# Adaptively modulated block with two gated FFNs around an attention mixer

A Trainium2 kernel in raw Bass, and a series of changes to it. Each change is traced through the code, then its result is given.

The kernel runs a gated FFN, a mixer with dilated and forget-gate attention, a second gated FFN and a final norm on 512 tokens of width 1024. The sync engine streams weights into two raw slots, ScalarE and VectorE split each slot into high and low float32r parts (w_hi, w_lo), and TensorE sums three products per block in PSUM banks. During the first FFN, GpSimd loads columns of ada_w into ada_ring, VectorE accumulates them into ada_acc, TensorE sums over partitions into banks[4], and VectorE adds the bias in cols to the result and writes the sum to mod. Explicit semaphores such as split_done, slot_used, ada_step, ada_mm and mod_ready order the engines, and also order dependent instructions within one engine.

## The inputs

The reference program's inputs, by name, type and shape:

~~~text
x: float32 [1, 512, 1024]
c: float32 [1, 1024]
ada_w: float32 [1, 1024, 9216]
ada_b: float32 [1, 9216]
norm_ffn1: float32 [1, 1024]
ffn1_w_gate: float32 [1, 1024, 2816]
ffn1_w_up: float32 [1, 1024, 2816]
ffn1_w_down: float32 [1, 2816, 1024]
norm_mix: float32 [1, 1024]
w_in: float32 [1, 1024, 5896]
forget_bias: float32 [1, 8]
w_branch_a: float32 [1, 256, 1024]
w_branch_b: float32 [1, 512, 1024]
w_out: float32 [1, 1024, 1024]
norm_ffn2: float32 [1, 1024]
ffn2_w_gate: float32 [1, 1024, 2816]
ffn2_w_up: float32 [1, 1024, 2816]
ffn2_w_down: float32 [1, 2816, 1024]
norm_final: float32 [1024]
~~~

## The kernel

This version passes the check below. Parts that the changes do not touch are left out, as marked.

~~~python
from contextlib import ExitStack
import concourse.bass as bass
from concourse import mybir
F32 = mybir.dt.float32
F32R = mybir.dt.float32r
I32 = mybir.dt.int32
ALU = mybir.AluOpType
ACT = mybir.ActivationFunctionType
AX = mybir.AxisListType
P = 128
D = 1024
T = 512
KC = D // P
TB = T // P
DFF = 2816
FB = DFF // P
SC = 256
E_ = 64
NG, GH, FH = 3, 4, 8
DILW, FOXW = NG * GH * E_, FH * E_
DILATION = (1, 4, 16)
EPS = 1e-6
NEG = -1e30
COL_Q, COL_K, COL_V = 0, DILW, 2 * DILW
COL_FQ = 3 * DILW
COL_FK, COL_FV, COL_F = COL_FQ + FOXW, COL_FQ + 2 * FOXW, COL_FQ + 3 * FOXW
COL_GA = COL_F + FH
GU_IT = DFF // SC
DOWN_PARTS = ((0, 8), (8, 8), (16, 6))
N_DOWN = (D // SC) * len(DOWN_PARTS)
N_FFN = 2 * GU_IT + N_DOWN
N_QKV, N_OVER, N_BR, N_OUT = 9, 14, 4, 4
S_MIX = N_FFN
S_OVER = S_MIX + N_QKV
S_BR = S_OVER + N_OVER
S_OUT = S_BR + N_BR
S_FFN2 = S_OUT + N_OUT
N_SLOTS = S_FFN2 + N_FFN
PRO_CHUNKS = 2 * KC
GU_PAIRS, DOWN_PAIRS = 2, 3
PAIR_STEPS = 2 * KC
SLOPE = [2.0 ** (-8.0 * (i + 1) / (NG * GH)) for i in range(NG * GH)]
# ... lines 43 to 58 left out
TILES = attention_tiles()
N_TILES = len(TILES)
LAST_TILE = {}
for _u, _t in enumerate(TILES):
    LAST_TILE[_t[0]] = _u
FIRST_FOX = 2 * GH + 2 * GH
COMB_LN, COMB_EXP = FIRST_FOX + 4, FIRST_FOX + 11
FIN_BANK = (0, 2, 6, 4)
JOBS = {t[0]: (t[1], t[2]) for t in TILES}
def mixer_columns():
    cols_ = [COL_V + SC * g for g in range(NG)]
    for g in range(NG):
        cols_ += [COL_Q + SC * g, COL_K + SC * g]
    for c0 in (COL_FQ, COL_FK, COL_FV):
        cols_ += [c0, c0 + SC]
    return cols_ + [COL_GA + SC * j for j in range(2 * D // SC)]
def key_blocks(group, t):
    if group == 0:
        return [t] if t == 0 else [t - 1, t]
    if group in (1, 2):
        return [t]
    return list(range(t + 1))
def build(nc, x, c, ada_w, ada_b, norm_ffn1, w_gate1, w_up1, w_down1, norm_mix, w_in, forget_bias,
          w_branch_a, w_branch_b, w_out, norm_ffn2, w_gate2, w_up2, w_down2, norm_final, out):
    ctx = ExitStack()
    with ctx:
        def sb(name, shape, dt=F32, where=ctx):
            return where.enter_context(nc.sbuf_tensor(name, shape, dt))
        def sem(name):
            return ctx.enter_context(nc.semaphore(name))
# ... lines 89 to 111 left out
        GAIN = 80
        banks = [ctx.enter_context(nc.psum_tensor(f"bank{i}", [P, T], F32)) for i in range(8)]
# ... lines 114 to 172 left out
        lse_dram = nc.dram_tensor("lse_scratch", [T, GH], F32).ap()
        gw_dram = nc.dram_tensor("gw_scratch", [T, GH], F32).ap()
# ... lines 175 to 181 left out
        hid_hi_ready, hid_ready = sem("hid_hi_ready"), sem("hid_ready")
        x_updated = sem("x_updated")
        sq_ready, stat_done = sem("sq_ready"), sem("stat_done")
        ident_step, const_ready = sem("ident_step"), sem("const_ready")
        rows_landed, fb_landed = sem("rows_landed"), sem("fb_landed")
        x_landed = [sem(f"x_landed{t}") for t in range(TB)]
        rows_turned, cols_ready, cact_ready = sem("rows_turned"), sem("cols_ready"), sem("cact_ready")
        x_turned, ss_ready = sem("x_turned"), sem("ss_ready")
        pro_landed = [sem(f"pro_landed{k}") for k in range(2 * KC)]
        ada_landed = [sem(f"ada_landed{s}") for s in range(2)]
        ada_step = sem("ada_step")
        ada_mm = sem("ada_mm")
        mod_ready = sem("mod_ready")
        coef_ready = sem("coef_ready")
        ss_step, neg_step = sem("ss_step"), sem("neg_step")
        var_ready, std_ready, rstd_step = sem("var_ready"), sem("std_ready"), sem("rstd_step")
        diag_ready, rstd_bc = sem("diag_ready"), sem("rstd_bc")
        t_ready, h32_ready, h_ready = sem("t_ready"), sem("h32_ready"), sem("h_ready")
        qkv_evac = sem("qkv_evac")
# ... lines 201 to 215 left out
        lse_out, lse_in, gw_out, gw_in = sem("lse_out"), sem("lse_in"), sem("gw_out"), sem("gw_in")
        y_turned, y0_ready, ysum_ready = sem("y_turned"), sem("y0_ready"), sem("ysum_ready")
        y_hi_ready, y_ready = sem("y_hi_ready"), sem("y_ready")
        sig_ready, br_ready = sem("sig_ready"), sem("br_ready")
        merge_step, msum_ready, merge_hi, merged = sem("merge_step"), sem("msum_ready"), sem("merge_hi"), sem("merged")
        xg_ready, fin_turned = sem("xg_ready"), sem("fin_turned")
        y_act, y_dve, out_done = sem("y_act"), sem("y_dve"), sem("out_done")
        BANKS = (KC // 2, KC // 2 + 2 * GU_IT)
        FFN_SLOT = (0, S_FFN2)
        N_PAIRS = GU_IT * GU_PAIRS + 2 * DOWN_PAIRS
        assert PRO_CHUNKS + 2 * N_PAIRS == 9 * KC
        def slot_size(n):
            for base in FFN_SLOT:
                if base + 2 * GU_IT <= n < base + N_FFN and (n - base - 2 * GU_IT) % 3 == 2:
                    return DOWN_PARTS[2][1] * SC
            return 6 * SC if S_BR <= n < S_OUT else KC * SC
        def landed(eng, n, loop=0):
            eng.wait_ge(raw_landed[n % 2], 16 * (n // 2 + 1) + loop)
            if S_BR <= n < S_OUT:
                eng.wait_ge(br_b_landed[n % 2], 16 * ((n - S_BR) // 2 + 1))
        block = ctx.enter_context(nc.Block())
        @block.sync
        def _(sp):
            def rows_of(w):
                return w.rearrange("(k p) c -> p k c", p=P)
            def slot_dst(n, nk, at=0):
                return raw[n % 2][:, at:at + nk * SC].rearrange("p (k c) -> p k c", k=nk)
            def load(n, nk, src, loop=0):
                if n >= 2:
                    sp.wait_ge(split_done, n - 1 + loop)
                sp.dma_start(slot_dst(n, nk), src).then_inc(raw_landed[n % 2], 16)
            def gate_up(base, wg, wu, i):
                for j, w in enumerate((wg, wu)):
                    load(base + j, KC, rows_of(w)[:, :, bass.ds(SC * i, SC)], 2 * i)
            def gate_up_from1(wg, wu, i):
                for j, w in enumerate((wg, wu)):
                    load(2 + j, KC, rows_of(w)[:, :, bass.ds(SC * i + SC, SC)], 2 * i)
            def down(base, w, j):
                for s in range(6):
                    k0, nk = DOWN_PARTS[s % 3]
                    load(base + s, nk, rows_of(w)[:, k0:k0 + nk, bass.ds(2 * SC * j + SC * (s // 3), SC)], 6 * j)
            for t in range(TB):
                sp.dma_start(x_nat[:, t, :], x[t * P:(t + 1) * P, :]).then_inc(x_landed[t], 16)
            for j, w in enumerate((w_gate1, w_up1)):
                for k in range(KC):
                    sp.dma_start(ada_pro[j][:, k, :], ada_w[k * P:(k + 1) * P, j * D:(j + 1) * D])\
                      .then_inc(pro_landed[j * KC + k], 16)
                load(j, KC, rows_of(w)[:, :, 0:SC])
            with sp.Fori(0, GU_IT - 1) as i:
                gate_up_from1(w_gate1, w_up1, i)
            with sp.Fori(0, 2) as j:
                down(2 * GU_IT, w_down1, j)
            for m, col in enumerate(mixer_columns()):
                load(S_MIX + m, KC, rows_of(w_in)[:, :, col:col + SC])
                if m == 0:
                    sp.wait_ge(slot_used, N_FFN)
                    sp.dma_start(wf[:, :, :], rows_of(w_in)[:, :, COL_F:COL_F + FH]).then_inc(wf_landed, 16)
            for d2 in range(N_BR):
                n = S_BR + d2
                load(n, 2, rows_of(w_branch_a)[:, :, d2 * SC:(d2 + 1) * SC])
                sp.dma_start(slot_dst(n, 4, at=2 * SC), rows_of(w_branch_b)[:, :, d2 * SC:(d2 + 1) * SC])\
                  .then_inc(br_b_landed[n % 2], 16)
            for d2 in range(N_OUT):
                load(S_OUT + d2, KC, rows_of(w_out)[:, :, d2 * SC:(d2 + 1) * SC])
            with sp.Fori(0, GU_IT) as i:
                gate_up(S_FFN2, w_gate2, w_up2, i)
            with sp.Fori(0, 2) as j:
                down(S_FFN2 + 2 * GU_IT, w_down2, j)
            for t in range(TB):
                sp.wait_ge(y_act, t + 1)
                sp.wait_ge(y_dve, t + 1)
                sp.dma_start(out[t * P:(t + 1) * P, :], y_sb[:, t, :]).then_inc(out_done, 16)
            sp.wait_ge(out_done, 16 * TB)
        @block.gpsimd
        def _(pool):
            pool.memset(ident[:, :], 0.0).then_inc(ident_step, 1)
            pool.memset(ones[:, :], 1.0).then_inc(const_ready, 1)
            pool.wait_ge(ident_step, 1)
            pool.affine_select(out=ident[:, :], in_=ident[:, :], compare_op=ALU.not_equal, fill=1.0,
                               base=0, pattern=[[-1, P]], channel_multiplier=1).then_inc(const_ready, 1)
            def ada_pair(pair, i=0):
                if pair:
                    pool.wait_ge(ada_step, PAIR_STEPS * pair + GU_PAIRS * PAIR_STEPS * i)
                for s in range(2):
                    col = (PRO_CHUNKS + 2 * pair + s) * P + 2 * GU_PAIRS * P * i
                    pool.dma_start(ada_ring[s][:, :, :],
                                   ada_w.rearrange("(k p) c -> p k c", p=P)[:, :, bass.ds(col, P)])\
                        .then_inc(ada_landed[s], 16)
            ada_pair(0)
            with pool.Fori(0, GU_IT) as i:
                for q in range(GU_PAIRS):
                    ada_pair(q + 1, i)
            for pair in range(GU_IT * GU_PAIRS + 1, N_PAIRS):
                ada_pair(pair)
            pool.wait_ge(slot_used, N_FFN)
            pool.iota(i_rel[:, :], pattern=[[-1, 2 * P]], base=P, channel_multiplier=1).then_inc(mask_step, 1)
            pool.memset(m_band[:, :], 0.0).then_inc(mask_step, 1)
            pool.memset(m_causal[:, :], 0.0).then_inc(mask_step, 1)
            pool.memset(nsel[:, :, :], 0.0).then_inc(mask_step, 1)
            pool.wait_ge(mask_step, 4)
            pool.affine_select(out=m_band[:, :], in_=m_band[:, :], compare_op=ALU.is_ge, fill=NEG, base=P,
                               pattern=[[-1, 2 * P]], channel_multiplier=1).then_inc(mask_step, 1)
            pool.wait_ge(mask_step, 5)
            pool.affine_select(out=m_band[:, :], in_=m_band[:, :], compare_op=ALU.is_ge, fill=NEG, base=0,
                               pattern=[[1, 2 * P]], channel_multiplier=-1).then_inc(mask_ready, 1)
            pool.affine_select(out=m_causal[:, :], in_=m_causal[:, :], compare_op=ALU.is_ge, fill=NEG, base=0,
                               pattern=[[-1, P]], channel_multiplier=1).then_inc(mask_ready, 1)
            pool.affine_select(out=nsel[:, :, :], in_=nsel[:, :, :], compare_op=ALU.not_equal, fill=-1.0, base=0,
                               pattern=[[-1, FH], [0, P]], channel_multiplier=1).then_inc(mask_ready, 1)
            pool.wait_ge(comb, 1)
            pool.dma_start(lse_dram.rearrange("(t p) h -> p t h", p=P),
                           lse[:, 0, :].rearrange("p (t h) -> p t h", t=TB)).then_inc(lse_out, 16)
            pool.wait_ge(lse_out, 16)
            pool.dma_start(lse[:, 0, :], lse_dram.rearrange("(i r) h -> i (r h)", r=TB)).then_inc(lse_in, 16)
            pool.wait_ge(comb, 8)
            pool.dma_start(gw_dram.rearrange("(i r) h -> i (r h)", r=TB), gw[:, 0, :]).then_inc(gw_out, 16)
            pool.wait_ge(gw_out, 16)
            pool.dma_start(gw0[:, :].rearrange("p (t h) -> p t h", t=TB),
                           gw_dram.rearrange("(t p) h -> p t h", p=P)).then_inc(gw_in, 16)
        @block.scalar
        def _(act):
            def hi(n, loop=0, loop_landed=0):
                landed(act, n, loop_landed)
                if n >= 2:
                    act.wait_ge(slot_used, n - 1 + loop)
                m = slot_size(n)
                act.activation(w_hi[n % 2][:, 0:m], raw[n % 2][:, 0:m], ACT.Copy).then_inc(split_hi, 1)
            def norm(q, shift_col):
                act.wait_ge(var_ready, q + 1)
                act.activation(std[:, :], var[:, :], ACT.Sqrt).then_inc(std_ready, 1)
                if q == 3:
                    return
                act.wait_ge(coef_ready, 1 if q == 0 else 3)
                for k in range(KC):
                    act.wait_ge(t_ready, KC * q + k + 1)
                    if k >= 2:
                        act.wait_ge(h_ready, KC * q + k - 1)
                    a, b = scale_a[:, q, k:k + 1], mod[:, shift_col + k:shift_col + k + 1]
                    act.activation(tmpB[:, k % 2, :], tmpA[:, k % 2, :], ACT.Identity, bias=b, scale=a)\
                       .then_inc(h32_ready, 1)
                    act.activation(h_hi[:, k, :], tmpA[:, k % 2, :], ACT.Identity, bias=b, scale=a)\
                       .then_inc(h32_ready, 1)
# ... lines 358 to 368 left out
            def ffn_down(fi, j, last=False):
                base, x0 = FFN_SLOT[fi] + 2 * GU_IT, 2 * KC * fi
                for s in range(6):
                    if s % 3 == 2:
                        squares(x0 + 2 * (s // 3), 4 * j, first=s == 2)
                    if not (last and s >= 4):
                        hi(base + s + 2, loop=6 * j, loop_landed=48 * j)
            def squares(x0, loop=0, first=False):
                for dd in range(2):
                    act.wait_ge(x_updated, x0 + dd + 1 + loop)
                    if not first:
                        act.wait_ge(stat_done, x0 + dd - 1 + loop)
                    act.activation(tmpA[:, dd, :], xT[:, bass.ds(x0 % KC + dd + loop, 1), :], ACT.Square)\
                       .then_inc(sq_ready, 1)
            def merge_hi_part(d):
                act.wait_ge(msum_ready, d + 1)
                act.activation(h_hi[:, d, :], tmpB[:, d % 2, :], ACT.Copy).then_inc(merge_hi, 1)
            act.dma_start(rows[0:72, :], ada_b.rearrange("(r p) -> r p", p=P)).then_inc(rows_landed, 16)
# ... lines 387 to 392 left out
            act.wait_ge(cols_ready, 1)
            act.activation(c_act[:, :], cols[:, 72:80], ACT.Silu).then_inc(cact_ready, 1)
            for t in range(TB):
                act.wait_ge(x_landed[t], 16)
# ... lines 397 to 416 left out
            def exp_tile(u):
                job, g, h, subs = TILES[u]
                act.wait_ge(max_ready, u + 1)
                if u >= 2:
                    act.wait_ge(turned, u - 1)
                for n, (t, c0, w) in enumerate(subs):
                    last = act.activation(tmpB[:, u % 2, c0:c0 + w], tmpA[:, u % 2, c0:c0 + w], ACT.Exp,
                                          bias=nmx[:, u % 2, n:n + 1], accum_out=zs[:, g, t, h:h + 1])
                last.then_inc(probs_ready, 1)
            def evac_pT(u):
                _, _, _, subs = TILES[u]
                w = subs[-1][1] + subs[-1][2]
                act.wait_ge(turned, u + 1)
                if u >= 2:
                    act.wait_ge(pv_ready, u - 1)
                act.activation(pT[:, u % 2, 0:w], banks[4 + u % 2][:, 0:w], ACT.Copy).then_inc(pT_ready, 1)
# ... lines 433 to 472 left out
            for d2 in range(N_OUT):
                squares(KC + 2 * d2)
                hi(S_OUT + d2 + 2)
            norm(2, 6 * KC)
            with act.Fori(0, GU_IT) as i:
                ffn_gate_up(1, i, hid2)
            for j in range(2):
                ffn_down(1, j, last=j == 1)
            for k in range(KC):
                act.activation(xT[:, k, :], xT[:, k, :], ACT.Copy, scale=cols[:, GAIN + 3 * KC + k:GAIN + 3 * KC + k + 1])\
                   .then_inc(xg_ready, 1)
            norm(3, None)
            for t in range(TB):
                act.wait_ge(fin_turned, 2 * t + 1)
                act.wait_ge(rstd_step, 4 * 4)
                act.activation(y_sb[:, t, 0:T], banks[FIN_BANK[t]][:, :], ACT.Copy, scale=rstd[:, t:t + 1]).then_inc(y_act, 1)
        @block.vector
        def _(dve):
            def lo(n, loop=0):
                dve.wait_ge(split_hi, n + 1 + loop)
                m = slot_size(n)
                dve.tensor_tensor(w_lo[n % 2][:, 0:m], raw[n % 2][:, 0:m], w_hi[n % 2][:, 0:m].bitcast(F32),
                                  ALU.subtract).then_inc(split_done, 1)
            def norm_stats(q):
                if q == 0:
                    dve.wait_ge(ss_ready, TB)
                else:
                    dve.wait_ge(stat_done, KC * q)
                    dve.tensor_reduce(ss[:, :], banks[5][:, 0:TB * KC].rearrange("p (t c) -> p t c", t=TB), AX.X,
                                      ALU.add).then_inc(ss_step, 1)
                    dve.wait_ge(ss_step, q)
                dve.tensor_scalar(var[:, :], ss[:, :], 1.0 / D, EPS, ALU.mult, ALU.add).then_inc(var_ready, 1)
                dve.wait_ge(std_ready, q + 1)
                dve.reciprocal(r0[:, :], std[:, :]).then_inc(rstd_step, 1)
                dve.wait_ge(rstd_step, 4 * q + 1)
                dve.tensor_tensor(nw[:, :], r0[:, :], r0[:, :], ALU.mult).then_inc(rstd_step, 1)
                dve.wait_ge(rstd_step, 4 * q + 2)
                dve.tensor_tensor(nw[:, :], nw[:, :], var[:, :], ALU.mult).then_inc(rstd_step, 1)
                dve.wait_ge(rstd_step, 4 * q + 3)
                dve.scalar_tensor_tensor(out=rstd[:, :], in0=nw[:, :], scalar=-3.0, in1=r0[:, :], op0=ALU.add,
                                         op1=ALU.mult).then_inc(neg_step, 1)
                dve.wait_ge(neg_step, q + 1)
                dve.tensor_scalar(rstd[:, :], rstd[:, :], -0.5, None, ALU.mult).then_inc(rstd_step, 1)
                dve.wait_ge(rstd_step, 4 * q + 4)
            def norm(q):
                norm_stats(q)
                dve.tensor_tensor(tmpB[:, 0, :].rearrange("p (t n) -> p t n", t=TB),
                                  ident[:, :].unsqueeze(1).broadcast_to([P, TB, P]),
                                  rstd[:, :].unsqueeze(2).broadcast_to([P, TB, P]), ALU.mult).then_inc(diag_ready, 1)
                dve.wait_ge(rstd_bc, q + 1)
                for k in range(KC + 1):
                    if k < KC:
                        if k >= 2:
                            dve.wait_ge(h32_ready, 2 * (KC * q + k - 1))
                        dve.tensor_tensor(tmpA[:, k % 2, :], banks[6][:, :], xT[:, k, :], ALU.mult).then_inc(t_ready, 1)
                    if k >= 1:
                        dve.wait_ge(h32_ready, 2 * (KC * q + k))
                        dve.tensor_tensor(h_lo[:, k - 1, :], tmpB[:, (k - 1) % 2, :], h_hi[:, k - 1, :].bitcast(F32),
                                          ALU.subtract).then_inc(h_ready, 1)
            def ada_pair(q, pair, batch, step, landed_):
                for k in range(KC):
                    for s in range(2):
                        acc, w, ck = ada_acc[2 * q + s], ada_ring[s][:, k, :], c_act[:, k:k + 1]
                        if k == 0:
                            dve.wait_ge(ada_landed[s], landed_)
                            dve.wait_ge(ada_mm, batch + 1)
                            dve.tensor_scalar(acc[:, :], w, ck, None, ALU.mult).then_inc(ada_step, 1)
                        else:
                            dve.wait_ge(ada_step, step + 2 * (k - 1) + s + 1)
                            dve.scalar_tensor_tensor(out=acc[:, :], in0=w, scalar=ck, in1=acc[:, :], op0=ALU.mult,
                                                     op1=ALU.add).then_inc(ada_step, 1)
            def ada_add(batch, col, n):
                dve.wait_ge(ada_mm, batch + 2)
                dve.tensor_tensor(mod[:, bass.ds(col, n)], banks[4][:, 0:n], cols[:, bass.ds(col, n)], ALU.add)\
                   .then_inc(mod_ready, 1)
            def gu(fi, i, hid):
                base, bank0, hid0 = FFN_SLOT[fi], BANKS[fi], 2 * GU_IT * fi
                per = GU_PAIRS * PAIR_STEPS
                if fi == 0:
                    ada_pair(0, 0, i, per * i, 16 * GU_PAIRS * i + 16)
                lo(base + 2, 2 * i)
                if fi == 0:
                    ada_pair(1, 1, i, per * i + PAIR_STEPS, 16 * GU_PAIRS * i + 32)
                for f in range(2):
                    dve.wait_ge(slot_used, base + 2 + 2 * i)
                    dve.wait_ge(bank01_free, bank0 + 1 + f + 2 * i)
                    dve.tensor_tensor(tmpB[:, f, :], banks[2 + f][:, :], tmpA[:, f, :], ALU.mult)\
                       .then_inc(bank23_free, 1)
                for f in range(2):
                    dve.wait_ge(hid_hi_ready, hid0 + 1 + f + 2 * i)
                    dve.tensor_tensor(hid[1][:, 2 * i + f, :], tmpB[:, f, :],
                                      hid[0][:, 2 * i + f, :].bitcast(F32), ALU.subtract).then_inc(hid_ready, 1)
                lo(base + 3, 2 * i)
                if fi == 0:
                    ada_add(i, PRO_CHUNKS + 2 * GU_PAIRS * i, 2 * GU_PAIRS)
            def add_to_x(g, used, x0, bank, loop_used=0, loop_x=0):
                for dd in range(2):
                    dve.wait_ge(slot_used, used + loop_used)
                    blk = bass.ds(x0 % KC + dd + loop_x, 1)
                    dve.scalar_tensor_tensor(out=xT[:, blk, :], in0=banks[bank + dd][:, :].unsqueeze(1),
                                             scalar=gate_c[:, g, blk], in1=xT[:, blk, :],
                                             op0=ALU.mult, op1=ALU.add).then_inc(x_updated, 1)
            def down(fi, j, last=False):
                base, x0 = FFN_SLOT[fi] + 2 * GU_IT, 2 * KC * fi
                done, per = GU_IT * GU_PAIRS, DOWN_PAIRS * PAIR_STEPS
                for s in range(6):
                    if s % 3 == 2:
                        add_to_x(2 * fi, base + s + 1, x0 + 2 * (s // 3), s // 3 * 2, 6 * j, 4 * j)
                    if not (last and s >= 4):
                        lo(base + s + 2, 6 * j)
                    if fi == 0 and s % 2 == 0:
                        q = s // 2
                        ada_pair(q, done + q, GU_IT + j, PAIR_STEPS * (done + q) + per * j,
                                 16 * (done + q + 1) + 16 * DOWN_PAIRS * j)
                if fi == 0:
                    ada_add(GU_IT + j, PRO_CHUNKS + 2 * done + 2 * DOWN_PAIRS * j, 2 * DOWN_PAIRS)
            def coef(q, sem_):
                return dve.scalar_tensor_tensor(out=scale_a[:, q, :], in0=mod[:, (3 * q + 1) * KC:(3 * q + 2) * KC],
                                                scalar=1.0, in1=cols[:, GAIN + KC * q:GAIN + KC * (q + 1)],
                                                op0=ALU.add, op1=ALU.mult)
            def gate(q):
                return dve.tensor_scalar(gate_c[:, q, :], mod[:, (3 * q + 2) * KC:(3 * q + 3) * KC],
                                         1.0 if q == 1 else 0.5, None, ALU.mult)
            dve.wait_ge(rows_turned, 1)
            dve.tensor_copy(cols[:, :], banks[7][:, 0:112]).then_inc(cols_ready, 1)
            for k in range(KC):
                dve.wait_ge(x_turned, k + 1)
                dve.tensor_copy(xT[:, k, :], banks[k % 4][:, :]).then_inc(bank01_free if k % 4 < 2 else bank23_free, 1)
            lo(0)
            dve.wait_ge(ada_mm, 1)
            dve.wait_ge(cols_ready, 1)
            dve.tensor_tensor(mod[:, 0:2 * KC], banks[4][:, 0:2 * KC], cols[:, 0:2 * KC], ALU.add).then_inc(mod_ready, 1)
            dve.wait_ge(mod_ready, 1)
            coef(0, None).then_inc(coef_ready, 1)
            norm(0)
            lo(1)
            with dve.Fori(0, GU_IT) as i:
                gu(0, i, hid1)
            dve.wait_ge(mod_ready, GU_IT + 1)
            gate(0).then_inc(coef_ready, 1)
            dve.wait_ge(coef_ready, 2)
            with dve.Fori(0, 2) as j:
                down(0, j)
            dve.wait_ge(mod_ready, GU_IT + 3)
            gate(1)
            gate(2)
            coef(1, None)
            coef(2, None).then_inc(coef_ready, 1)
            norm(1)
            dve.wait_ge(wf_hi_ready, 1)
            dve.tensor_tensor(wf_lo[:, :, :], wf[:, :, :], wf_hi[:, :, :].bitcast(F32), ALU.subtract).then_inc(wf_ready, 1)
            dve.wait_ge(mask_ready, 3)
            dve.tensor_copy(rel[:, :], i_rel[:, :])
            dve.tensor_scalar(i_and[:, :], i_rel[:, P:2 * P], DILATION[2] // DILATION[1] - 1, None, ALU.bitwise_and)\
               .then_inc(res_ready, 1)
            dve.wait_ge(res_ready, 1)
            dve.scalar_tensor_tensor(out=m_res[:, :], in0=i_and[:, :], scalar=NEG, in1=m_causal[:, :],
                                     op0=ALU.mult, op1=ALU.add).then_inc(res_ready, 1)
            def evac_qkv(m):
                for b in range(2):
# ... lines 633 to 641 left out
                    if g:
                        view = view.rearrange("p (i r) -> p r i", r=TB)
                        dst = dst.rearrange("p (r i) -> p r i", r=TB)
                    dve.tensor_scalar(dst, view, 1.0 if is_k else 0.125, None, ALU.mult).then_inc(qkv_evac, 1)
            for m in range(N_QKV):
                evac_qkv(m)
                lo(S_MIX + 2 + m)
                if m == 1:
                    dve.wait_ge(f_ready, 1)
                    dve.wait_ge(fb_landed, 16)
                    dve.tensor_tensor(ft[0][:, :, :], banks[7][:, 0:TB * FH].rearrange("p (t h) -> p t h", t=TB),
                                      fb_bc[:, :].unsqueeze(1).broadcast_to([P, TB, FH]), ALU.add).then_inc(f_step, 1)
                    dve.wait_ge(f_step, 1)
                    dve.tensor_scalar(ft[2][:, :, :], ft[0][:, :, :], -1.0, None, ALU.mult).then_inc(f_step, 1)
                    dve.wait_ge(f_step, 2)
                    dve.tensor_tensor(ft[1][:, :, :], ft[0][:, :, :], ft[2][:, :, :], ALU.min).then_inc(f_step, 1)
# ... lines 658 to 673 left out
            def alibi_tile(job, g, h):
                slope = -SLOPE[g * GH + h] * (DILATION[1] if g else 1)
                w, mask = (2 * P, m_band[:, :]) if g == 0 else (P, m_causal[:, :] if g == 1 else m_res[:, :])
                r = rel[:, :] if g == 0 else rel[:, P:2 * P]
                dve.scalar_tensor_tensor(out=alibi[:, job % 2, 0:w], in0=r, scalar=slope, in1=mask,
                                         op0=ALU.mult, op1=ALU.add).then_inc(alibi_ready, 1)
                dve.wait_ge(alibi_ready, job + 1)
            def bias_tile(u):
                job, g, h, subs = TILES[u]
                w = subs[-1][1] + subs[-1][2]
                S, B = banks[2 + u % 2], tmpA[:, u % 2, :]
# ... lines 685 to 689 left out
                if g == 0 and subs[0][0] == 0:
                    dve.tensor_tensor(B[:, 0:P], S[:, 0:P], alibi[:, job % 2, P:2 * P], ALU.add)
                    dve.tensor_tensor(B[:, P:w], S[:, P:w], alibi[:, job % 2, :], ALU.add).then_inc(scores_read, 1)
                elif g < 3:
                    n = 2 if g == 0 else TB
                    dve.tensor_tensor(B[:, 0:w].rearrange("p (n c) -> p n c", n=n),
                                      S[:, 0:w].rearrange("p (n c) -> p n c", n=n),
                                      alibi[:, job % 2, 0:w // n].unsqueeze(1).broadcast_to([P, n, w // n]),
                                      ALU.add).then_inc(scores_read, 1)
                else:
                    dve.wait_ge(ck_free, h + 1)
# ... lines 701 to 720 left out
                t0, n = subs[0][0], len(subs)
                dve.tensor_scalar(nmx[:, u % 2, 0:n], mx[:, g, t0:t0 + n, h], -1.0, None, ALU.mult).then_inc(max_ready, 1)
            def finish_job(job):
                g, h = JOBS[job]
                dve.wait_ge(pv_ready, LAST_TILE[job] + 1)
                dve.reciprocal(rz[:, job % 2, :], zs[:, g, :, h]).then_inc(rz_ready, 1)
                dve.wait_ge(rz_ready, job + 1)
                dst = o_dil[:, g, :, h * E_:(h + 1) * E_] if g < 3 else o_fox[:, :, h * E_:(h + 1) * E_]
                dve.tensor_tensor(dst, banks[6 + job % 2][:, 0:TB * E_].rearrange("p (t e) -> p t e", t=TB),
                                  rz[:, job % 2, :].unsqueeze(2).broadcast_to([P, TB, E_]), ALU.mult).then_inc(o_free, 1)
            def evac_over(m, f):
# ... lines 732 to 736 left out
                if m < 2:
                    dve.tensor_scalar(fq[:, 2 * m + f, :], banks[f][:, :], 0.125, None, ALU.mult).then_inc(free, 1)
                elif m < 4:
                    dve.tensor_copy(fk[:, 2 * (m - 2) + f, :], banks[f][:, :]).then_inc(free, 1)
# ... lines 741 to 745 left out
            def per_head(ap):
                return ap.unsqueeze(2).broadcast_to([P, TB * GH, E_])
            def combine(s):
                def tt(out_, a, b, op):
                    dve.tensor_tensor(out_, a, b, op).then_inc(comb, 1)
                    n_comb[0] += 1
                    dve.wait_ge(comb, n_comb[0])
# ... lines 753 to 799 left out
            for fb in range(2):
                dve.wait_ge(y_turned, 2 * fb + 2)
                dve.wait_ge(y0_ready, fb + 1)
                dve.tensor_tensor(tmpB[:, fb, :].rearrange("p (i r) -> p r i", r=TB),
                                  banks[3 + 2 * fb][:, :].rearrange("p (r i) -> p r i", r=TB),
                                  tmpA[:, fb, :].rearrange("p (i r) -> p r i", r=TB), ALU.add).then_inc(ysum_ready, 1)
            for fc in range(4):
                dve.wait_ge(y_hi_ready, fc + 1)
# ... lines 808 to 813 left out
            def merge_lo(d):
                dve.wait_ge(merge_hi, d + 1)
                dve.tensor_tensor(h_lo[:, d, :], tmpB[:, d % 2, :], h_hi[:, d, :].bitcast(F32), ALU.subtract)\
                   .then_inc(merged, 1)
            for d in range(KC):
                b0 = 4 * (d // 2 % 2) + 2 * (d % 2)
                if d % 2 == 0:
                    dve.wait_ge(br_ready, d // 2 + 1)
                else:
                    dve.wait_ge(slot_used, S_BR + d // 2 + 1)
                dve.wait_ge(sig_ready, d + 1)
                if d >= 1:
                    dve.wait_ge(msum_ready, d)
                for x_ in range(2):
                    dve.tensor_tensor(tmpA[:, x_, :], banks[b0 + x_][:, :], gates[:, KC * x_ + d, :], ALU.mult)\
                       .then_inc(merge_step, 1)
                dve.wait_ge(merge_step, 2 * d + 2)
                dve.tensor_tensor(tmpB[:, d % 2, :], tmpA[:, 0, :], tmpA[:, 1, :], ALU.add).then_inc(msum_ready, 1)
                if d >= 1:
                    merge_lo(d - 1)
                if d % 2 == 1:
                    lo(S_BR + d // 2 + 2)
# ... lines 836 to 839 left out
            norm(2)
            with dve.Fori(0, GU_IT) as i:
                gu(1, i, hid2)
            for j in range(2):
# ... lines 844 to 850 left out
        def _(pe):
            def mm3(out_, a, b, first, last):
                pe.matmul(out_, a[0], b[0], start=first, stop=False)
                pe.matmul(out_, a[0], b[1], start=False, stop=False)
                return pe.matmul(out_, a[1], b[0], start=False, stop=last)
            def w_blk(n, k, f, at=0):
                c0 = at + k * SC + f * P
                return w_hi[n % 2][:, c0:c0 + P], w_lo[n % 2][:, c0:c0 + P]
            def h_blk(k, sl=slice(0, T)):
                return h_hi[:, k, sl], h_lo[:, k, sl]
            def gate_up(fi, i):
                base, bank0, q = FFN_SLOT[fi], BANKS[fi], 2 * fi
                for j in range(2):
                    n = base + j
                    pe.wait_ge(split_done, n + 1 + 2 * i)
                    pe.wait_ge(bank23_free if j else bank01_free, bank0 + 2 * i)
                    for k in range(KC):
                        if j == 0:
                            pe.wait_ge(h_ready, KC * q + k + 1)
                        for f in range(2):
                            last = mm3(banks[2 * j + f][:, :], w_blk(n, k, f), h_blk(k), k == 0, k == KC - 1)
                    last.then_inc(slot_used, 1)
                if fi == 0:
                    per = GU_PAIRS * PAIR_STEPS
                    ada_sum(i, per * i + per, 2 * GU_PAIRS)
            def ada_sum(batch, step, n):
                pe.wait_ge(ada_step, step)
                pe.wait_ge(mod_ready, batch + 1)
                for s in range(n):
                    last = pe.matmul(banks[4][:, s:s + 1], ada_acc[s][:, :], ones[:, 0:1], start=True, stop=True)
                last.then_inc(ada_mm, 1)
            def stats(x0, loop=0, loop_col=0):
                for dd in range(2):
                    pe.wait_ge(sq_ready, x0 + dd + 1 + loop)
                    for t in range(TB):
                        last = pe.matmul(banks[5][:, bass.ds(KC * t + x0 % KC + dd + loop_col, 1)],
                                         tmpA[:, dd, t * P:(t + 1) * P], ones[:, 0:1], start=True, stop=True)
                    last.then_inc(stat_done, 1)
            def down(fi, j, hid):
                base, x0, hid0 = FFN_SLOT[fi] + 2 * GU_IT, 2 * KC * fi, 2 * GU_IT * fi
                pe.wait_ge(bank01_free, BANKS[fi] + 2 * GU_IT)
                pe.wait_ge(bank23_free, BANKS[fi] + 2 * GU_IT)
                for s in range(6):
                    n, (k0, nk) = base + s, DOWN_PARTS[s % 3]
                    pe.wait_ge(split_done, n + 1 + 6 * j)
                    pe.wait_ge(hid_ready, hid0 + min(k0 + nk, FB))
                    for k in range(nk):
                        for dd in range(2):
                            last = mm3(banks[2 * (s // 3) + dd][:, :], w_blk(n, k, dd),
                                       (hid[0][:, k0 + k, :], hid[1][:, k0 + k, :]), k0 + k == 0, k0 + k == FB - 1)
                    last.then_inc(slot_used, 1)
                    if s == 3:
                        stats(x0, 4 * j, 4 * j)
                stats(x0 + 2, 4 * j, 4 * j)
                if fi == 0:
                    done, per = GU_IT * GU_PAIRS * PAIR_STEPS, DOWN_PAIRS * PAIR_STEPS
                    ada_sum(GU_IT + j, done + per + per * j, 2 * DOWN_PAIRS)
            def rstd_rows(q):
                pe.wait_ge(diag_ready, q + 1)
                pe.matmul(banks[6][:, :], ones[:, :], tmpB[:, 0, :], start=True, stop=True).then_inc(rstd_bc, 1)
# ... lines 911 to 920 left out
                last.then_inc(x_turned, 1)
            pe.wait_ge(cact_ready, 1)
            for j in range(2):
                for k in range(KC):
                    pe.wait_ge(pro_landed[j * KC + k], 16)
                    for f in range(KC):
                        last = pe.matmul(banks[4][:, j * KC + f:j * KC + f + 1], ada_pro[j][:, k, f * P:(f + 1) * P],
                                         c_act[:, k:k + 1], start=(j == 0 and k == 0 and f == 0), stop=(k == KC - 1),
                                         skip_group_check=True)
            last.then_inc(ada_mm, 1)
            rstd_rows(0)
            with pe.Fori(0, GU_IT) as i:
                gate_up(0, i)
            with pe.Fori(0, 2) as j:
                down(0, j, hid1)
            rstd_rows(1)
            def tokens(g, t):
                return slice(t * P, (t + 1) * P) if g == 0 else slice(t, T, TB)
            for m in range(N_QKV):
# ... lines 940 to 986 left out
            def turn_probs(u):
                _, _, _, subs = TILES[u]
                pe.wait_ge(probs_ready, u + 1)
                if u >= 2:
                    pe.wait_ge(pT_ready, u - 1)
                for c0 in range(0, subs[-1][1] + subs[-1][2], P):
                    last = pe.transpose(banks[4 + u % 2][:, c0:c0 + P], tmpB[:, u % 2, c0:c0 + P], ident[:, :])
                last.then_inc(turned, 1)
# ... lines 995 to 1005 left out
                        v = dv[g][:, b, h * E_:(h + 1) * E_] if g < 3 else fv[:, b, h * E_:(h + 1) * E_]
                        last = pe.matmul(banks[6 + job % 2][:, t * E_:(t + 1) * E_],
                                         pT[:, u % 2, c0 + i_ * P:c0 + (i_ + 1) * P], v,
                                         start=i_ == 0, stop=i_ == len(blocks) - 1)
                last.then_inc(pv_ready, 1)
            pe.wait_ge(qkv_evac, 2 * N_QKV)
            for m in range(N_OVER):
                n = S_OVER + m
                pe.wait_ge(split_done, n + 1)
                steps = []
                for f in range(2):
                    if m in (4, 5):
                        steps += [(f, t, k) for t in (2 * f, 2 * f + 1) for k in range(KC)]
                    else:
                        steps += [(f, None, k) for k in range(KC)]
                third = -(-len(steps) // 3)
                for j in range(3):
                    for f, t, k in steps[j * third:(j + 1) * third]:
                        if k == 0 and (t is None or t % 2 == 0):
                            if m >= 1:
                                pe.wait_ge(p1_free if f else p0_free, m)
                            if f == 0 and 0 <= m - 1 - 4 < FH:
                                pe.wait_ge(ck_free, m - 4)
                        if t is None:
                            last = mm3(banks[f][:, :], w_blk(n, k, f), h_blk(k), k == 0, k == KC - 1)
                        else:
                            last = mm3(banks[f][:, t % 2 * SC:(t % 2 + 1) * SC], h_blk(k, slice(t * P, (t + 1) * P)),
                                       (w_hi[n % 2][:, k * SC:(k + 1) * SC], w_lo[n % 2][:, k * SC:(k + 1) * SC]),
                                       k == 0, k == KC - 1)
                        if k == KC - 1 and t in (None, 1, 3):
                            last.then_inc(slot_used if f else proj_ready, 1)
                    s = 3 * m + j
# ... lines 1038 to 1063 left out
            for d2 in range(N_BR):
                n = S_BR + d2
                pe.wait_ge(split_done, n + 1)
                if d2 >= 2:
                    pe.wait_ge(msum_ready, 2 * (d2 - 1))
                for dd in range(2):
                    b0 = 4 * (d2 % 2) + 2 * dd
# ... lines 1071 to 1103 left out
_INS = ["x", "c", "ada_w", "ada_b", "norm_ffn1", "ffn1_w_gate", "ffn1_w_up", "ffn1_w_down", "norm_mix", "w_in",
        "forget_bias", "w_branch_a", "w_branch_b", "w_out", "norm_ffn2", "ffn2_w_gate", "ffn2_w_up", "ffn2_w_down",
        "norm_final"]
def kernel(**inputs):
# ... lines 1108 to 1113 left out
    for name in _INS:
# ... lines 1115 to 1118 left out
        args.append(nc.dram_tensor(f"in_{name}", a.shape, _mybir.dt.from_np(a.dtype), kind="ExternalInput").ap())
    args.append(nc.dram_tensor("out_y", (T, D), F32, kind="ExternalOutput").ap())
# ... lines 1121 to 1124 left out
~~~

## The check

Each version is built for the chip and then run in the instruction-level simulator with its race detector on. The run must end, and the outputs must be finite and agree with the reference within bounds. A version can fail by a data race (a PSUM bank conflict among them), a semaphore race, a deadlock, NaN or inf, wrong values, a read of memory that it has not written, or a refusal by the build. The simulator fills memory that was never written with NaN and refuses most reads of bytes that still belong to an earlier tile.

## Change 1, to the kernel above

~~~diff
--- before.py
+++ after.py
@@ -613,7 +613,7 @@
             dve.wait_ge(coef_ready, 2)
             with dve.Fori(0, 2) as j:
                 down(0, j)
-            dve.wait_ge(mod_ready, GU_IT + 3)
+            dve.wait_ge(mod_ready, GU_IT + 2)
             gate(1)
             gate(2)
             coef(1, None)
~~~

The change lowers the count of mod_ready for which the vector engine waits before gate(1), gate(2), coef(1) and coef(2), from GU_IT + 3 to GU_IT + 2. Two things are to be checked: whether every column of mod that coef(2) reads is written by that count, and whether the last ada_add of down(0, j) has completed its write to mod before gate(2) reads it.

mod_ready is raised once by the prologue's add, eleven times in gu and twice in down(0, j), 14 in all. Batch i of gu writes four columns of mod from 16 + 4i, so i = 10 writes 56 to 59 at count 12. In down, j = 0 writes 60 to 65 at count 13 and j = 1 writes 66 to 71 at count 14. coef(2) reads columns 56 to 63, and count 13 covers them.

gate(2) reads mod[:, (3 * q + 2) * KC:(3 * q + 3) * KC], columns 64 to 71. Six of these come from the ada_add that closes down with j = 1. GU_IT + 2 is 13, reached one add earlier, and no other wait stands between that last ada_add and gate(2).

The VectorE page of the Trainium skill says program order alone does not make a same-engine read-after-write safe. It also measured that one intervening op, here gate(1), removes the stale read, so the check's rule is what breaks. The read of mod by gate(2) races with the last ada_add's write.

Verdict: it fails with a data race.

Result: the version failed with a data race.

~~~text
RaceCondition: Single-core race (core 0)
READ(mod) without proper synchronization with prior op WRITE(mod) which is DVE instruction #584, but this READ is only synchronized with DVE instructions through #582.
Prior Instruction I-1831 : DVE TensorTensor out=[dt.float32@mod_set:R[DVE_tmp_1838][[72, 128], [1, 6]]] in=[dt.float32@bank4_set:[[512, 128], [1, 6]], dt.float32@cols_set:R[DVE_tmp_1836][[112, 128], [1, 6]]] op=AluOpType.add  update:S[mod_ready]++1
Current Instruction I-1844 : DVE TensorScalarPtr out=[dt.float32@gate_c_set+16:[[24, 128], [1, 8]]] in=[dt.float32@mod_set+64:[[72, 128], [1, 8]], 0.5] op0=AluOpType.mult reverse0=False op1=AluOpType.bypass reverse1=False apply_transpose=False is_tensor_scalar_addr=False is_scalar_tensor_tensor=False is_tensor_tensor_scan=False negate_second_output=False 
~~~

## Change 2, to the kernel above

~~~diff
--- before.py
+++ after.py
@@ -608,7 +608,7 @@
             lo(1)
             with dve.Fori(0, GU_IT) as i:
                 gu(0, i, hid1)
-            dve.wait_ge(mod_ready, GU_IT + 1)
+            dve.wait_ge(mod_ready, GU_IT)
             gate(0).then_inc(coef_ready, 1)
             dve.wait_ge(coef_ready, 2)
             with dve.Fori(0, 2) as j:
~~~

The change lowers the count of mod_ready for which the vector engine waits before gate(0), from GU_IT + 1 to GU_IT. Two things are to be checked: whether the columns 2 * KC to 3 * KC of mod that gate(0) reads are all written by that count, and whether the write of the last ada_add in gu is ordered before every later read of its columns.

gate(0) reads mod columns 2 * KC to 3 * KC, that is 16 to 23. ada_add in gu writes four columns from PRO_CHUNKS + 2 * GU_PAIRS * i: i = 0 gives 16 to 19 and i = 1 gives 20 to 23. The prologue's add takes mod_ready to 1, so these two take it to 2 and 3. Count 11 stands for the prologue and batches 0 to 9, columns 0 to 55, and the eight columns are among them.

The add outside the count is that of i = 10, columns 56 to 59. coef(2) reads 56 to 63 and stands behind dve.wait_ge(mod_ready, GU_IT + 3), which is 14 and includes that add. gate(1) and gate(2) read 40 to 47 and 64 to 71, coef(1) reads 32 to 39, and norm(2, 6 * KC) reads 48 to 55. ScalarE's norm with q of 1 or 2 waits for coef_ready at 3, which coef(2) raises. The adds in down write from 60 on.

On the bank side, ada_sum(GU_IT + j, ...) with j = 0 still waits for mod_ready at 12, so banks[4] is not rewritten before the i = 10 add has read it.

Verdict: it passes the check.

Result: the version passed the check.

## Change 3, to the kernel above

~~~diff
--- before.py
+++ after.py
@@ -535,7 +535,7 @@
                         acc, w, ck = ada_acc[2 * q + s], ada_ring[s][:, k, :], c_act[:, k:k + 1]
                         if k == 0:
                             dve.wait_ge(ada_landed[s], landed_)
-                            dve.wait_ge(ada_mm, batch + 1)
+                            dve.wait_ge(ada_mm, batch)
                             dve.tensor_scalar(acc[:, :], w, ck, None, ALU.mult).then_inc(ada_step, 1)
                         else:
                             dve.wait_ge(ada_step, step + 2 * (k - 1) + s + 1)
~~~

The change lowers by one the count of ada_mm for which ada_pair on the vector engine waits before its first write to an accumulator. Two things are to be checked: whether the previous batch's ada_sum has finished reading ada_acc before the tensor_scalar at k == 0 overwrites it, and whether that order also holds from the last gu batch into the first batch of down.

The prologue takes ada_mm to 1 and ada_sum(b, ...) takes it to b + 2. Before batch b overwrites ada_acc, ada_sum of b - 1 must be done, which is count b + 1; the line in ada_pair now asks for b. Earlier in the same vector stream stands ada_add of b - 1, whose dve.wait_ge(ada_mm, batch + 2) is a wait for b + 1. The tensor_scalar at k == 0 is issued only after that wait has passed. The increment sits on the last matmul of ada_sum, and the TensorE page of the Trainium skill states that matmuls complete in program order, so all reads of ada_acc are over. Batch 0 has no earlier sum to wait for.

In down, j = 0 is batch 11 and needs 12; ada_add of batch 10, at the end of the last gu, waited for 12. With j = 1, batch 12 needs 13, and ada_add of batch 11 closed the previous trip with a wait for 13. ada_acc[4] and ada_acc[5] have no reader in gu, where ada_sum takes four accumulators. Every overwrite follows its reads.

Verdict: it passes the check.

Result: the version passed the check.

## Change 4, on top of change 3

~~~diff
--- before.py
+++ after.py
@@ -188,6 +188,7 @@
         rows_turned, cols_ready, cact_ready = sem("rows_turned"), sem("cols_ready"), sem("cact_ready")
         x_turned, ss_ready = sem("x_turned"), sem("ss_ready")
         pro_landed = [sem(f"pro_landed{k}") for k in range(2 * KC)]
+        pro_sum, pro_mod = sem("pro_sum"), sem("pro_mod")
         ada_landed = [sem(f"ada_landed{s}") for s in range(2)]
         ada_step = sem("ada_step")
         ada_mm = sem("ada_mm")
@@ -222,9 +223,8 @@
         y_act, y_dve, out_done = sem("y_act"), sem("y_dve"), sem("out_done")
         BANKS = (KC // 2, KC // 2 + 2 * GU_IT)
         FFN_SLOT = (0, S_FFN2)
-        N_PAIRS = GU_IT * GU_PAIRS + 2 * DOWN_PAIRS
-        assert PRO_CHUNKS + 2 * N_PAIRS == 9 * KC
-        def slot_size(n):
+        N_PRE = 2
+        def silent_n(n):
             for base in FFN_SLOT:
                 if base + 2 * GU_IT <= n < base + N_FFN and (n - base - 2 * GU_IT) % 3 == 2:
                     return DOWN_PARTS[2][1] * SC
@@ -293,20 +293,21 @@
             pool.wait_ge(ident_step, 1)
             pool.affine_select(out=ident[:, :], in_=ident[:, :], compare_op=ALU.not_equal, fill=1.0,
                                base=0, pattern=[[-1, P]], channel_multiplier=1).then_inc(const_ready, 1)
-            def ada_pair(pair, i=0):
-                if pair:
-                    pool.wait_ge(ada_step, PAIR_STEPS * pair + GU_PAIRS * PAIR_STEPS * i)
+            def ada_pair(first, step0, loop_cols, loop_step):
                 for s in range(2):
-                    col = (PRO_CHUNKS + 2 * pair + s) * P + 2 * GU_PAIRS * P * i
+                    if s == 0:
+                        pool.wait_ge(ada_step, step0 + loop_step)
                     pool.dma_start(ada_ring[s][:, :, :],
-                                   ada_w.rearrange("(k p) c -> p k c", p=P)[:, :, bass.ds(col, P)])\
+                                   ada_w.rearrange("(k p) c -> p k c", p=P)[:, :, bass.ds(loop_cols + (first + s) * P, P)])\
                         .then_inc(ada_landed[s], 16)
-            ada_pair(0)
             with pool.Fori(0, GU_IT) as i:
                 for q in range(GU_PAIRS):
-                    ada_pair(q + 1, i)
-            for pair in range(GU_IT * GU_PAIRS + 1, N_PAIRS):
-                ada_pair(pair)
+                    ada_pair(PRO_CHUNKS + 2 * q, PAIR_STEPS * q, 2 * GU_PAIRS * P * i, GU_PAIRS * PAIR_STEPS * i)
+            done = GU_IT * GU_PAIRS
+            with pool.Fori(0, 2) as j:
+                for q in range(DOWN_PAIRS):
+                    ada_pair(PRO_CHUNKS + 2 * done + 2 * q, PAIR_STEPS * (done + q),
+                             2 * DOWN_PAIRS * P * j, DOWN_PAIRS * PAIR_STEPS * j)
             pool.wait_ge(slot_used, N_FFN)
             pool.iota(i_rel[:, :], pattern=[[-1, 2 * P]], base=P, channel_multiplier=1).then_inc(mask_step, 1)
             pool.memset(m_band[:, :], 0.0).then_inc(mask_step, 1)
@@ -338,7 +339,7 @@
                 landed(act, n, loop_landed)
                 if n >= 2:
                     act.wait_ge(slot_used, n - 1 + loop)
-                m = slot_size(n)
+                m = silent_n(n)
                 act.activation(w_hi[n % 2][:, 0:m], raw[n % 2][:, 0:m], ACT.Copy).then_inc(split_hi, 1)
             def norm(q, shift_col):
                 act.wait_ge(var_ready, q + 1)
@@ -490,7 +491,7 @@
         def _(dve):
             def lo(n, loop=0):
                 dve.wait_ge(split_hi, n + 1 + loop)
-                m = slot_size(n)
+                m = silent_n(n)
                 dve.tensor_tensor(w_lo[n % 2][:, 0:m], raw[n % 2][:, 0:m], w_hi[n % 2][:, 0:m].bitcast(F32),
                                   ALU.subtract).then_inc(split_done, 1)
             def norm_stats(q):
@@ -542,7 +543,7 @@
                             dve.scalar_tensor_tensor(out=acc[:, :], in0=w, scalar=ck, in1=acc[:, :], op0=ALU.mult,
                                                      op1=ALU.add).then_inc(ada_step, 1)
             def ada_add(batch, col, n):
-                dve.wait_ge(ada_mm, batch + 2)
+                dve.wait_ge(ada_mm, batch + 1)
                 dve.tensor_tensor(mod[:, bass.ds(col, n)], banks[4][:, 0:n], cols[:, bass.ds(col, n)], ALU.add)\
                    .then_inc(mod_ready, 1)
             def gu(fi, i, hid):
@@ -599,21 +600,21 @@
                 dve.wait_ge(x_turned, k + 1)
                 dve.tensor_copy(xT[:, k, :], banks[k % 4][:, :]).then_inc(bank01_free if k % 4 < 2 else bank23_free, 1)
             lo(0)
-            dve.wait_ge(ada_mm, 1)
+            dve.wait_ge(pro_sum, 1)
             dve.wait_ge(cols_ready, 1)
-            dve.tensor_tensor(mod[:, 0:2 * KC], banks[4][:, 0:2 * KC], cols[:, 0:2 * KC], ALU.add).then_inc(mod_ready, 1)
-            dve.wait_ge(mod_ready, 1)
+            dve.tensor_tensor(mod[:, 0:2 * KC], banks[4][:, 0:2 * KC], cols[:, 0:2 * KC], ALU.add).then_inc(pro_mod, 1)
+            dve.wait_ge(pro_mod, 1)
             coef(0, None).then_inc(coef_ready, 1)
             norm(0)
             lo(1)
             with dve.Fori(0, GU_IT) as i:
                 gu(0, i, hid1)
-            dve.wait_ge(mod_ready, GU_IT + 1)
+            dve.wait_ge(mod_ready, GU_IT)
             gate(0).then_inc(coef_ready, 1)
             dve.wait_ge(coef_ready, 2)
             with dve.Fori(0, 2) as j:
                 down(0, j)
-            dve.wait_ge(mod_ready, GU_IT + 3)
+            dve.wait_ge(mod_ready, GU_IT + 2)
             gate(1)
             gate(2)
             coef(1, None)
@@ -875,7 +876,7 @@
                     ada_sum(i, per * i + per, 2 * GU_PAIRS)
             def ada_sum(batch, step, n):
                 pe.wait_ge(ada_step, step)
-                pe.wait_ge(mod_ready, batch + 1)
+                pe.wait_ge(mod_ready, batch)
                 for s in range(n):
                     last = pe.matmul(banks[4][:, s:s + 1], ada_acc[s][:, :], ones[:, 0:1], start=True, stop=True)
                 last.then_inc(ada_mm, 1)
@@ -927,7 +928,7 @@
                         last = pe.matmul(banks[4][:, j * KC + f:j * KC + f + 1], ada_pro[j][:, k, f * P:(f + 1) * P],
                                          c_act[:, k:k + 1], start=(j == 0 and k == 0 and f == 0), stop=(k == KC - 1),
                                          skip_group_check=True)
-            last.then_inc(ada_mm, 1)
+            last.then_inc(pro_sum, 1)
             rstd_rows(0)
             with pe.Fori(0, GU_IT) as i:
                 gate_up(0, i)
@@ -1012,6 +1013,8 @@
             for m in range(N_OVER):
                 n = S_OVER + m
                 pe.wait_ge(split_done, n + 1)
+                for f in range(2):
+                    pass
                 steps = []
                 for f in range(2):
                     if m in (4, 5):
~~~

The change gives the prologue its own semaphores pro_sum and pro_mod, renumbers ada_mm and mod_ready, restructures the ada_ring loads into two loops, and renames slot_size. Two things are to be checked: whether the prologue's read of banks[4] precedes the first ada_sum's writes, and whether each ada_ring load fetches its pair's columns only after the previous pair's ada_step counts.

The prologue's add reads banks[4][:, 0:2 * KC] and increments pro_mod, and the vector engine waits for pro_mod at 1 before coef(0), norm(0) and gu. ada_sum of batch 0 waits for mod_ready at 0, which holds nothing back, but also for ada_step at 32. Those 32 increments come from two ada_pair calls in gu, issued after the pro_mod wait, so the read precedes the matmuls. For batch b, ada_sum raises ada_mm to b + 1, the count ada_add awaits, while ada_pair awaits b. ada_add raises mod_ready to b + 1, which the next ada_sum awaits. Counts 11 and 13 before the gates cover all adds so far.

In the first GpSimd loop, pair p = 2i + q loads from column (16 + 2p + s) * P after ada_step reaches 16 * q + 32 * i = 16p. In the second, p = 22 + 3j + q gives the same two formulas. A pair is 8 values of k by 2 of s, 16 steps, so 16p means earlier pairs have read both rings. The wait at s == 0 precedes both loads.

Verdict: it passes the check.

Result: the version passed the check.
